# A change to a kernel

A Trainium2 kernel in Tile for eight cores. Each change is traced through the code before it is run; then its result is given, and at the end why.

## The inputs

From the reference program:

~~~python
D_MODEL = 2048
BATCH = 1
SEQ = 256
DEPTH = 1
HEAD_DIM = 128
MIX_WIDTH = D_MODEL
GDN_WIDTH = MIX_WIDTH // 2
MOBA_WIDTH = MIX_WIDTH - GDN_WIDTH
GDN_HEADS = GDN_WIDTH // HEAD_DIM
MOBA_HEADS = MOBA_WIDTH // HEAD_DIM
CONV_WIDTH = 4
GDN_CHUNK = 64
MOBA_BLOCK = 256
MOBA_TOPK = 3
MOBA_QCHUNK = 16
MEM_LEN = 256
MEM_HEADS = 4
MEM_WIDTH = MEM_HEADS * HEAD_DIM
D_FF = 4 * D_MODEL
NORM_EPS = 1e-6
IN_SPLITS = (GDN_WIDTH, GDN_WIDTH, GDN_WIDTH, GDN_WIDTH, GDN_HEADS, GDN_HEADS,
             MOBA_WIDTH, MOBA_WIDTH, MOBA_WIDTH)
IN_WIDTH = sum(IN_SPLITS)
kernel_name = 'hybrid_gdn_moba_block'
F32 = jnp.float32
_drawn_inputs = setup_float32
def setup_float32(seed: int = 0) -> dict:
    key = jax.random.key(0)
    ks = jax.random.split(key, 24)
    nrm = lambda kk, shape, fan_in: jax.random.normal(kk, shape, F32) * fan_in ** -0.5
    gain = lambda kk, n: 1.0 + 0.02 * jax.random.normal(kk, (DEPTH, n), F32)
    dt = jnp.exp(jax.random.uniform(ks[5], (DEPTH, GDN_HEADS), F32, np.log(1e-3), np.log(1e-1)))
    return {
        'x': jax.random.normal(ks[0], (BATCH, SEQ, D_MODEL), F32),
        'mem': jax.random.normal(ks[1], (BATCH, MEM_LEN, D_MODEL), F32),
        'pre_mix_norm': gain(ks[2], D_MODEL),
        'w_in': nrm(ks[3], (DEPTH, D_MODEL, IN_WIDTH), D_MODEL),
        'conv_w': nrm(ks[4], (DEPTH, CONV_WIDTH, 3 * GDN_WIDTH), CONV_WIDTH),
        'a_log': jnp.log(jax.random.uniform(ks[6], (DEPTH, GDN_HEADS), F32, 1.0, 16.0)),
        'dt_bias': dt + jnp.log(-jnp.expm1(-dt)),
        'gdn_norm_w': gain(ks[7], HEAD_DIM),
        'w_out': nrm(ks[8], (DEPTH, MIX_WIDTH, D_MODEL), MIX_WIDTH),
        'post_mix_norm': gain(ks[9], D_MODEL),
        'pre_mem_norm': gain(ks[10], D_MODEL),
        'mem_kv_norm': gain(ks[11], D_MODEL),
        'w_mq': nrm(ks[12], (DEPTH, D_MODEL, MEM_WIDTH), D_MODEL),
        'w_mk': nrm(ks[13], (DEPTH, D_MODEL, MEM_WIDTH), D_MODEL),
        'w_mv': nrm(ks[14], (DEPTH, D_MODEL, MEM_WIDTH), D_MODEL),
        'w_mo': nrm(ks[15], (DEPTH, MEM_WIDTH, D_MODEL), MEM_WIDTH),
        'post_mem_norm': gain(ks[16], D_MODEL),
        'pre_mlp_norm': gain(ks[17], D_MODEL),
        'w_up': nrm(ks[18], (DEPTH, D_MODEL, D_FF), D_MODEL),
        'w_down': nrm(ks[19], (DEPTH, D_FF, D_MODEL), D_FF),
        'post_mlp_norm': gain(ks[20], D_MODEL),
    }
def setup_float32(seed=0):
    import zlib
    import numpy as np
    out = dict(_drawn_inputs(seed))
    spreads = {}
    factors = {'gdn_norm_w': 4.431,
     'post_mix_norm': 3.825,
     'pre_mem_norm': 4.91,
     'mem_kv_norm': 3.389,
     'post_mem_norm': 45.393,
     'pre_mlp_norm': 51.857,
     'post_mlp_norm': 86.044}
    for name, (base, spread) in spreads.items():
        noise = np.random.default_rng([zlib.crc32(name.encode()), seed]).standard_normal(out[name].shape)
        drawn = base * np.exp(spread * noise) if base else spread * noise
        out[name] = __import__('jax').numpy.asarray(drawn.astype(out[name].dtype))
    for name, factor in factors.items():
        out[name] = (out[name] * factor).astype(out[name].dtype)
    return out
def setup_inputs():
    return {k: jnp.asarray(v).astype(jnp.bfloat16) for k, v in setup_float32(0).items()}
~~~

## The kernel

This version passes the check below. Parts that the changes do not touch are left out, as marked.

~~~python
import ml_dtypes
import numpy as np
import concourse.bass as bass
from concourse import mybir
F32 = mybir.dt.float32
BF = mybir.dt.bfloat16
HF = mybir.dt.float16
ACT = mybir.ActivationFunctionType
ALU = mybir.AluOpType
AX = mybir.AxisListType
S8 = ("core_a", "core_b", "hbm")
EPS = 1e-6
NEG = -1e30
D = 2048
T = 256
def input_shard_spec():
    return {
        "mem": (None, "hbm", None),
        "w_mk": (None, None, ("core_a", "core_b")),
        "w_mv": (None, None, ("core_a", "core_b")),
        "w_up": (None, None, S8),
        "w_down": (None, S8, None),
    }
class Bank:
    def __init__(self, make):
        self.make, self.tile, self.left, self.free_at, self.prev = make, None, 0, None, None
    def __getitem__(self, k):
        if self.tile is None:
            self.tile = self.make()
        return self.tile[k]
class Sched:
    LAT = {"P": 0.2, "A": 0.15, "V": 0.15, "G": 0.15, "X": 0.0}
    def __init__(self, t0):
        self.ops, self.wr, self.t0 = [], {}, t0
    def op(self, eng, dur, fn, r=(), w=(), ps=(), need=1, at=0.0):
        o = dict(i=len(self.ops), eng=eng, dur=dur, fn=fn, deps=[], ps=list(ps), need=need, at=at, succ=[])
        for t in r:
            assert t in self.wr, t
            for d in self.wr[t]:
                if d not in o["deps"]:
                    o["deps"].append(d)
        for t in w:
            self.wr.setdefault(t, []).append(o["i"])
        for b in o["ps"]:
            b.left += 1
            if eng == "P":
                if b.prev is not None and b.prev not in o["deps"]:
                    o["deps"].append(b.prev)
                b.prev = o["i"]
        for d in o["deps"]:
            self.ops[d]["succ"].append(o["i"])
        self.ops.append(o)
        return o
    def arrive(self, tok, at):
        self.op("X", 0.0, None, w=[tok], at=at)
    def run(self):
        ops = self.ops
        for o in reversed(ops):
            o["cp"] = o["dur"] + max([ops[x]["cp"] + self.LAT[o["eng"]] for x in o["succ"]], default=0.0)
        nd = [len(o["deps"]) for o in ops]
        ready = [o["i"] for o in ops if nd[o["i"]] == 0]
        free = {}
        banks = 8
        rel = []
        while ready:
            best = {}
            starts = {}
            for i in ready:
                o = ops[i]
                t = max(free.get(o["eng"], self.t0), o["at"]) if o["eng"] != "X" else o["at"]
                for d in o["deps"]:
                    p = ops[d]
                    lat = self.LAT[p["eng"]]
                    if p["eng"] == "P" and o["eng"] == "P":
                        lat = 0.0
                    t = max(t, p["end"] + lat)
                new = [b for b in o["ps"] if b.free_at is None and not getattr(b, "live", False)]
                if new:
                    live = sorted(rel)
                    tb = t
                    k = 0
                    avail = banks - sum(1 for x in live if x > tb)
                    while avail < o["need"] and k < len(live):
                        if live[k] > tb and live[k] != float("inf"):
                            tb = live[k]
                        avail = banks - sum(1 for x in live if x > tb)
                        k += 1
                    if avail < o["need"]:
                        continue
                    t = tb
                starts[i] = t
            assert starts, "no op can take a PSUM bank"
            tmin = min(starts.values())
            first = min((i for i in starts if starts[i] <= tmin + 1e-9), key=lambda i: -ops[i]["cp"])
            eng = ops[first]["eng"]
            i = max((i for i in starts if ops[i]["eng"] == eng and starts[i] <= tmin + 0.03), key=lambda i: ops[i]["cp"])
            o = ops[i]
            o["start"] = starts[i]
            o["end"] = o["start"] + o["dur"]
            if eng != "X":
                free[eng] = o["end"] if eng != "V" and eng != "A" else o["end"] + 0.01
            for b in o["ps"]:
                if not getattr(b, "live", False):
                    b.live = True
                    b.slot = len(rel)
                    rel.append(float("inf"))
                b.left -= 1
                b.last = max(getattr(b, "last", 0.0), o["end"])
                if b.left == 0:
                    rel[b.slot] = b.last + 0.2
            if o["fn"] is not None:
                o["fn"]()
            ready.remove(i)
            for x in o["succ"]:
                nd[x] -= 1
                if nd[x] == 0:
                    ready.append(x)
        assert all("end" in o for o in ops)
def _consts():
    i = np.arange(128)
# ... lines 121 to 126 left out
    def neg(mask):
        return np.where(mask, 0.0, NEG).astype(np.float32)
# ... lines 129 to 138 left out
def _pack(d, dt):
    off, parts, n = {}, [], 0
    for k, v in d.items():
        off[k] = (n, v.shape[1])
        parts.append(v)
        n += v.shape[1]
    return off, np.ascontiguousarray(np.concatenate(parts, axis=1).astype(dt)), n
def kernel(tc, ins, outs):
    nc = tc.nc
    PE, DVE, SC, PL, SP = nc.tensor, nc.vector, nc.scalar, nc.gpsimd, nc.sync
    ET = mybir.EngineType
# ... lines 150 to 153 left out
    foff, farr, fn = _pack(ffd, np.float32)
# ... lines 155 to 163 left out
        nc.allow_non_contiguous_dma(reason="small loads"),
    ):
        def ps(shape=(128, 512), dt=F32):
            return psp.tile(list(shape), dt, tag="ps", name="pst")
        def sb(shape, dt, name, **kw):
            return pool.tile(list(shape), dt, name=name, tag=kw.pop("tag", name), **kw)
        SC.preload_act_table_set("natural_log_exp_and_others")
        epst = sb([128, 1], F32, "epst")
        PL.memset(epst[:], EPS)
        def rsq(dst, src, scale=1.0):
            SC.activation(dst, src, ACT.Ln, bias=epst[:, 0:1], scale=scale)
            SC.activation(dst, dst, ACT.Exp, scale=-0.5)
        def sigm(dst, src, nscale):
            SC.activation(dst, src, ACT.Exp, scale=nscale)
            SC.activation(dst, dst, ACT.Ln, bias=1.0)
            SC.activation(dst, dst, ACT.Exp, scale=-1.0)
        pid = SP.partition_id()
        pida = SC.partition_id()
        wup = sb([128, 16, 1024], BF, "wup")
        wupf = wup[:].rearrange("p k c -> p (k c)").bitcast(F32)
        ntemp = [0]
        def tf(n=256):
            ntemp[0] += n
            assert ntemp[0] <= 6656
            return wupf[:, 8192 - ntemp[0]:8192 - ntemp[0] + n]
        def tfh(*shape):
            n = int(np.prod(shape))
            t = tf(n // 2).bitcast(HF)
            return t.rearrange("p (a b) -> p a b", b=shape[-1]) if len(shape) > 1 else t
        paced = []
        def wload(out, in_, depth=3):
            i = SP.dma_start(out=out, in_=in_)
            if len(paced) >= depth:
                tc.add_manual_dep(i.ins, paced[-depth].ins.name, mybir.DependencyInfo(
                    mybir.DependencyClass.Sync, mybir.DependencyReason.DATA), reason="pace")
            paced.append(i)
            return i
        x_sb = sb([128, 2, D], BF, "x_sb", tag="xm")
        xv = ins["x"][0].rearrange("(j p) d -> p j d", p=128)
        wrow = sb([16, 128], BF, "wrow")
        crow = sb([12, 128], BF, "crow")
        cbh = sb([128, bn + hn], BF, "cbh")
# ... lines 206 to 209 left out
        hdr = sb([128, 9], F32, "hdr")
        wi = ins["w_in"][0].rearrange("(k p) c -> p k c", p=128)
        win = sb([128, 7, 16, 128], BF, "win", tag="big1")
        order = [("k", 1024), ("v", 2048), ("q", 0), ("mk", 5136), ("mq", 4112), ("z", 3072), ("mv", 6160)]
        W = {nm: win[:, gi] for gi, (nm, off) in enumerate(order)}
        offs = dict(order)
        def load_w(nm):
            SP.dma_start(out=W[nm], in_=wi[:, :, bass.ds(pid * 128 + offs[nm], 128)])
        SC.dma_start(out=wrow[:], in_=ins["pre_mix_norm"][0].rearrange("(k p) -> k p", p=128))
        SC.dma_start(out=crow[:], in_=ins["conv_w"][0].rearrange("t (g c) -> g t c", g=3)[:, :, bass.ds(pida * 128, 128)])
        for qd in range(4):
            SP.dma_start(out=x_sb[:, :, 512 * qd:512 * (qd + 1)], in_=xv[:, :, 512 * qd:512 * (qd + 1)])
        SP.dma_start(out=w16[:], in_=wi[:, :, 4096:4112])
        load_w("k")
        SC.dma_start(out=hdr[:], in_=hd_d[bass.ds(pida, 1), :].broadcast_to([128, 9]))
        SC.dma_start(out=hsc[:, 0:1], in_=ins["a_log"][0:1, bass.ds(pida, 1)].broadcast_to([128, 1]))
        SC.dma_start(out=hsc[:, 1:2], in_=ins["dt_bias"][0:1, bass.ds(pida, 1)].broadcast_to([128, 1]))
        SP.dma_start(out=cbh[:], in_=cb_d[:])
        load_w("v")
        load_w("q")
        load_w("mk")
        gnw = sb([128, 1], BF, "gnw")
        SP.dma_start(out=gnw[:], in_=ins["gdn_norm_w"][0].rearrange("(p o) -> p o", o=1))
        load_w("mq")
        load_w("z")
        wout = sb([128, 2, D], BF, "wout")
        wload(wout[:, 0], ins["w_out"][0][bass.ds(pid * 128, 128), :])
        load_w("mv")
        wload(wout[:, 1], ins["w_out"][0][bass.ds(pid * 128 + 1024, 128), :])
        cf = sb([128, fn], F32, "cf")
        SP.dma_start(out=cf[:], in_=cf_d[:])
        xo = sb([128, 512], BF, "xo")
        nw = {}
        xr = ins["x"][0].rearrange("(h t) d -> h t d", h=2)
        def load_norm(nm):
            t = sb([128, 512], BF, nm)
            SP.dma_start(out=t[:], in_=ins[nm][0:1, :].rearrange("o (c f) -> c o f", f=512).broadcast_to([4, 32, 512]))
            nw[nm] = t
        memw = sb([128, 2, D], BF, "memw", tag="xm")
        mem_sb = memw[:, 0]
        wload(mem_sb, ins["mem"][0])
        kvw = sb([128, 16], BF, "kvw")
        SP.dma_start(out=kvw[:], in_=ins["mem_kv_norm"][0].rearrange("(p k) -> p k", k=16))
        wmk = memw[:, 1].rearrange("p (k c) -> p k c", c=128)
        wload(wmk, ins["w_mk"][0].rearrange("(p k) c -> p k c", k=16))
        wmv = sb([128, 16, 128], BF, "wmv")
        wload(wmv[:], ins["w_mv"][0].rearrange("(p k) c -> p k c", k=16))
        for ch in range(4):
            SP.dma_start(out=xo[32 * ch:32 * ch + 32, :], in_=xr[:, bass.ds(pid * 16, 16), 512 * ch:512 * ch + 512])
        load_norm("post_mix_norm")
        load_norm("pre_mem_norm")
        wmem = sb([128, 2, 4 * D], BF, "wmem")
        wmq = wmem[:, 0].rearrange("p (k c) -> p k c", c=512)
        for i in range(4):
            wload(wmq[:, 4 * i:4 * i + 4], ins["w_mq"][0].rearrange("(k p) c -> p k c", p=128)[:, 4 * i:4 * i + 4])
        wmo = wmem[:, 1].rearrange("p (k c) -> p k c", c=D)
        for i in range(4):
            wload(wmo[:, i], ins["w_mo"][0][128 * i:128 * i + 128, :])
        load_norm("post_mem_norm")
        load_norm("pre_mlp_norm")
        def load_up():
            for i in (0, 2, 4, 6, 1, 3, 5, 7):
                wload(wup[:, 2 * i:2 * i + 2], ins["w_up"][0].rearrange("(k p) c -> p k c", p=128)[:, 2 * i:2 * i + 2])
        def load_dn(a, b):
            for i in range(a, b):
                wload(wdn[i], ins["w_down"][0][128 * i:128 * i + 128, :])
        wdnt = sb([128, 8, D], BF, "wdnt", tag="big1")
        wdn = [wdnt[:, i] for i in range(8)]
        load_norm("post_mlp_norm")
        def CB(nm):
            o, n = boff[nm]
            return cb[:, o:o + n]
        def CF(nm):
            o, n = foff[nm]
            return cf[:, o:o + n]
        def CH(nm):
            o, n = hoff[nm]
            return chf[:, o:o + n]
        kv_all = sb([128, 8, 256], HF, "kv_all")
        r1 = sb([128, 2, D], HF, "r1")
        h3_all = sb([128, 2, 8, 256], BF, "h3_all")
        r2 = r1[:].bitcast(BF)
        o_all = h3_all
        cc_ctx = tc.collective(
            replica_groups=[list(range(8))],
            shared_outs=[kv_all[:], r1[:], h3_all[:]],
            sems=sem_n,
        )
        cc = cc_ctx.__enter__()
        sems = list(cc.sems)
        idt = sb([128, 128], BF, "ident")
        PL.memset(idt[:], 0.0)
        PL.affine_select(out=idt[:], in_=idt[:], pattern=[[-1, 128]], compare_op=ALU.not_equal, fill=1.0, base=0, channel_multiplier=1)
        ident = idt[:]
# ... lines 304 to 311 left out
        PL.affine_select(out=trif[:], in_=onef[:], pattern=[[1, 128]], compare_op=ALU.is_ge, fill=0.0, base=0, channel_multiplier=-1)
# ... lines 313 to 321 left out
        S = Sched(9.5)
        op = S.op
        def bank(shape=(128, 512), dt=F32):
            return Bank(lambda: ps(shape, dt))
        def dP(n, f32=False):
            return max(0.03, n * 0.00052) * (4 if f32 else 1)
        def dV(n):
            return 0.07 + n / 960.0
        def dA(n):
            return 0.07 + n / 1150.0
        def mm(o, l, rh, n, rd, wt, pb, start=True, stop=True, f32=False, need=1, tp=None):
            kw = {} if tp is None else {"tile_position": tp}
            op("P", dP(n, f32), lambda: PE.matmul(o(), l(), rh(), start=start, stop=stop, **kw), r=rd, w=[wt], ps=[pb], need=need)
        def act(dst, src, func, n, rd, wt, pb=(), **kw):
            op("A", dA(n), lambda: SC.activation(dst(), src(), func, **kw), r=rd, w=[wt], ps=pb)
        def rsq_op(dst, src, n, rd, wt, pb=(), scale=1.0):
            op("A", dA(n), lambda: SC.activation(dst, src(), ACT.Ln, bias=epst[:, 0:1], scale=scale), r=rd, w=[wt + "_ln"], ps=pb)
            op("A", dA(n), lambda: SC.activation(dst, dst, ACT.Exp, scale=-0.5), r=[wt + "_ln"], w=[wt])
        def sigm_op(dst, src, nscale, n, rd, wt, pb=()):
            op("A", dA(n), lambda: SC.activation(dst, src(), ACT.Exp, scale=nscale), r=rd, w=[wt + "_e"], ps=pb)
            op("A", dA(n), lambda: SC.activation(dst, dst, ACT.Ln, bias=1.0), r=[wt + "_e"], w=[wt + "_l"])
            op("A", dA(n), lambda: SC.activation(dst, dst, ACT.Exp, scale=-1.0), r=[wt + "_l"], w=[wt])
        def ve(fn, n, rd, wt, pb=()):
            op("V", dV(n), fn, r=rd, w=[wt], ps=pb)
        for tok, at in (("ident", 10.6), ("identf", 11.5), ("wrow", 11.4), ("x0", 11.5), ("x1", 12.3), ("x2", 13.1), ("x3", 13.9), ("crow", 13.5),
                        ("w16", 15.0), ("Wk", 17.9), ("hsc", 17.0), ("hdr", 17.0), ("cbh", 19.0), ("Wv", 21.9), ("Wq", 24.8), ("Wmk", 27.8), ("gnw", 28.0),
                        ("Wmq", 30.7), ("Wz", 33.6), ("wout0", 35.2), ("Wmv", 38.1), ("wout1", 39.7), ("cf", 40.0), ("mem", 41.6), ("kvw", 41.7), ("wmk", 43.2),
                        ("wmv", 44.8), ("xo", 46.5), ("n1", 46.5), ("n2", 46.8), ("wmq", 54.0), ("wmo", 60.0), ("n3", 60.0), ("n4", 60.0)):
            S.arrive(tok, at)
        wcol = sb([128, 28], F32, "wcol")
        b_w, b_c = bank((128, 1024), BF), bank((128, 1024), BF)
        op("P", 0.03, lambda: PE.transpose(b_w[:, 0:16], wrow[:], ident[0:16, 0:16]), r=["wrow", "ident"], w=["pw"], ps=[b_w])
        ve(lambda: DVE.tensor_copy(wcol[:, 0:16], b_w[:, 0:16]), 16, ["pw"], "wcol", [b_w])
        op("P", 0.03, lambda: PE.transpose(b_c[:, 0:12], crow[:], ident[0:12, 0:12]), r=["crow", "ident"], w=["pc_"], ps=[b_c])
        ve(lambda: DVE.tensor_copy(wcol[:, 16:28], b_c[:, 0:12]), 12, ["pc_"], "ccol", [b_c])
        diag = {}
        for gi, nm in ((1, "k"), (2, "v"), (0, "q")):
            diag[nm] = sb([128, 4, 128], HF, "diag_" + nm)
            for tap in range(4):
                op("G", 0.574, lambda nm=nm, gi=gi, tap=tap: PL.tensor_scalar(
                    diag[nm][:, tap], identh, wcol[:, 16 + 4 * gi + tap:17 + 4 * gi + tap], None, ALU.mult), r=["ccol"], w=["diag_" + nm])
        xT = sb([128, 16, T], HF, "xT", tag="send")
# ... lines 364 to 366 left out
        for qd in range(4):
            b = bank((128, 4, T), BF)
            for k4 in range(4):
                for j in range(2):
                    op("P", 0.07, lambda b=b, k4=k4, j=j, kt=4 * qd + k4: PE.transpose(
                        b[:, k4, 128 * j:128 * j + 128], x_sb[:, j, 128 * kt:128 * kt + 128], ident), r=["x%d" % qd, "ident"], w=["pt%d" % qd], ps=[b])
            if qd % 2 == 0:
                op("V", 1.14, lambda b=b, qd=qd: DVE.tensor_tensor(
# ... lines 375 to 385 left out
        XT = ["xT0", "xT1", "xT2", "xT3"]
# ... lines 387 to 394 left out
        def proj(nm):
            b = bank()
            for kt in range(16):
                op("P", dP(256), lambda b=b, kt=kt: PE.matmul(b[:, 0:T], W[nm][:, kt, :], xT[:, kt, :], start=(kt == 0), stop=(kt == 15)),
                   r=["W" + nm, "xT%d" % (kt // 4)], w=["pj_" + nm], ps=[b], need=1 if nm == "k" else 3)
            return b
# ... lines 401 to 431 left out
        R = tf(512).rearrange("p (a b c) -> p a b c", a=2, b=2)
# ... lines 433 to 459 left out
        def raw_op(nm, b):
            ve(lambda: DVE.tensor_tensor(raws[nm][:, 3:3 + T], b[:, 0:T], rbc[:], ALU.mult), 256, ["pj_" + nm, "rbc"], "raw_" + nm, [b])
        def silu_norm(nm, b, dst, scale):
            raw_op(nm, b)
            bc = bank()
# ... lines 465 to 479 left out
        for j in range(2):
# ... lines 481 to 484 left out
            MU = sb([128, 2, 128], HF, "MU%d" % j)
            C = sb([128, 4, 128], HF, "C%d" % j)
# ... lines 487 to 515 left out
        for j in range(2):
            ve(lambda j=j: DVE.tensor_scalar(vb[j][:], sv[:, 128 * j:128 * j + 128], beta[:, j:j + 1], None, ALU.mult), 64, ["sv", "beta"], "vb%d" % j)
        def evac(j, dst, src, n, rd, wt, b, scale=None):
            if j == 0:
                if scale is None:
                    ve(lambda: DVE.tensor_copy(dst, src()), n, rd, wt, [b])
                else:
                    ve(lambda: DVE.tensor_scalar(dst, src(), scale, None, ALU.mult), n, rd, wt, [b])
            else:
                act(lambda: dst, src, ACT.Copy, n, rd, wt, [b], scale=1.0 if scale is None else scale)
        def fl(t):
            return t.rearrange("p a b -> p (a b)")
        TT = []
        for j in range(2):
            MU, X0, C = MUs[j], X0s[j], Cs[j]
            J = str(j)
# ... lines 532 to 553 left out
            for lv in range(4):
                b = bank()
                mm(lambda b=b: b[:, 0:128], lambda C=C, lv=lv: C[:, lv], lambda Dt=Dt: Dt[:, 0], 128, ["C" + J, "D%d" % lv + J], "pY%d" % lv + J, b)
                Y = tfh(128)
# ... lines 558 to 560 left out
                def dstep(b=b, Dt=Dt, Y=Y, n=n, lv=lv):
                    PE.matmul(b[:, 0:128], Dt[:, 1], Y, start=False, stop=(lv == 3))
                    if lv < 3:
                        PE.matmul(b[:, 128:256], Y, Dt[:, 1], start=False, stop=True)
# ... lines 565 to 573 left out
        AT = [sb([128, 128], HF, "AT%d" % j) for j in range(2)]
# ... lines 575 to 589 left out
        PT = sb([128, 3, 128], HF, "PT")
# ... lines 591 to 620 left out
        ve(lambda b=b: DVE.tensor_copy(vn0[:], b[:, 0:128]), 128, ["pu"], "vn0", [b])
        b = bank()
        mm(lambda b=b: b[:, 0:128], lambda: kbg[1][:], lambda: TT[1][:, 0], 128, ["D41", "kbg1"], "pwT", b)
        act(lambda: nwT[:], lambda b=b: b[:, 0:128], ACT.Copy, 128, ["pwT"], "nwT", [b], scale=-1.0)
        b = bank()
        mm(lambda b=b: b[:, 0:128], lambda: ktl[0][:], lambda: vn0[:], 128, ["vn0", "ktl0"], "pS", b)
        ve(lambda b=b: DVE.tensor_copy(S1[:], b[:, 0:128]), 128, ["pS"], "S1", [b])
        b = bank()
        mm(lambda b=b: b[:, 0:128], lambda: TT[1][:, 0], lambda: vb[1][:], 128, ["D41", "vb1"], "pv1a", b, stop=False)
        mm(lambda b=b: b[:, 0:128], lambda: nwT[:], lambda: S1[:], 128, ["pv1a", "nwT", "S1"], "pv1", b, start=False)
        ve(lambda b=b: DVE.tensor_copy(vn1[:], b[:, 0:128]), 128, ["pv1"], "vn1", [b])
        b_o = bank()
        mm(lambda: b_o[:, 0:128], lambda: vn0[:], lambda: AT[0][:], 128, ["vn0", "AT0"], "po0", b_o)
        mm(lambda: b_o[:, 128:256], lambda: S1[:], lambda: qg[:], 128, ["S1", "qg", "po0"], "po1a", b_o, stop=False)
        mm(lambda: b_o[:, 128:256], lambda: vn1[:], lambda: AT[1][:], 128, ["po1a", "vn1", "AT1"], "po", b_o, start=False)
        sqo = sb([128, T], BF, "sq_o")
        act(lambda: sqo[:], lambda: b_o[:, 0:T], ACT.Square, 256, ["po"], "sqo", [b_o], scale=128.0 ** -0.5)
        b = bank()
        mm(lambda b=b: b[:, 0:T], lambda: onesh[:], lambda: sqo[:], 256, ["sqo"], "pno", b)
        rno, on = tf(), tf()
        rsq_op(rno, lambda b=b: b[:, 0:T], 256, ["pno"], "rno", [b])
        ve(lambda: DVE.tensor_tensor(on, b_o[:, 0:T], zr, ALU.mult), 256, ["po", "zg"], "on", [b_o])
        yT = sb([128, 2, T], HF, "yT", tag="junk2")
        ve(lambda: DVE.tensor_tensor(yT[:, 0], on, rno, ALU.mult), 256, ["on", "rno", "ssr"], "yT0")
        mv = sb([128, 2, 128], HF, "mv")
        for j in range(2):
            b = bank()
            for kt in range(16):
                mm(lambda b=b: b[:, 0:128], lambda j=j, kt=kt: xT[:, kt, 128 * j:128 * j + 128], lambda kt=kt: W["mv"][:, kt, :], 128, ["Wmv"] + XT, "pmv%d" % j, b,
                   start=(kt == 0), stop=(kt == 15), need=2)
            if j == 0:
                act(lambda: mv[:, 0], lambda b=b: b[:, 0:128], ACT.Copy, 128, ["pmv0", "rstd"], "mv0", [b], scale=rstd[:, 0:1])
            else:
                ve(lambda b=b: DVE.tensor_scalar(mv[:, 1], b[:, 0:128], rstd[:, 1:2], None, ALU.mult), 128, ["pmv1", "rstd"], "mv1", [b])
        b = bank()
        mm(lambda b=b: b[:, 0:128], lambda: mv[:, 0], lambda: PT[:, 0], 128, ["mv0", "PT0"], "pmo0", b)
        act(lambda: yT[:, 1, 0:128], lambda b=b: b[:, 0:128], ACT.Copy, 128, ["pmo0", "ssr"], "yT10", [b])
        b = bank()
        mm(lambda b=b: b[:, 0:128], lambda: mv[:, 0], lambda: PT[:, 1], 128, ["mv0", "PT1"], "pmo1a", b, stop=False)
        mm(lambda b=b: b[:, 0:128], lambda: mv[:, 1], lambda: PT[:, 2], 128, ["mv1", "pmo1a"], "pmo1", b, start=False)
        ve(lambda b=b: DVE.tensor_copy(yT[:, 1, 128:256], b[:, 0:128]), 128, ["pmo1", "ssr"], "yT11", [b])
        hold = {}
        def mix_ev(h, ch, b):
            if ch == 0 and h == 0:
                hold["mixp"] = sb([128, 2, D], HF, "mixp", tag="send")
            dst = hold["mixp"][:, h, 512 * ch:512 * ch + 512]
            if ch % 2 == 0:
                DVE.tensor_copy(dst, b[:, :])
            else:
                SC.activation(dst, b[:, :], ACT.Copy)
        def mix_send(h):
            inc = cc.remote_dma_broadcast_einops(r1[:, h, :], hold["mixp"][:, h, :], remote_sem=sems[1 + h], rearrange="R (S a) c -> S (R a) c")
            cc.wait_inc(sems[1 + h], inc, acquire=[r1[:, h, :]])
        ALLP = ["pj_" + nm for nm in ("k", "v", "q", "mk", "mq", "z")] + ["pmv0", "pmv1", "pg_0", "pg_1"]
        for h in range(2):
            for ch in range(4):
                b = bank()
                mm(lambda b=b: b[:, :], lambda h=h: yT[:, 0, 128 * h:128 * h + 128], lambda ch=ch: wout[:, 0, 512 * ch:512 * ch + 512], 512,
                   ["yT0", "wout0"] + (["yT11"] if h else []), "pm%d%da" % (h, ch), b, stop=False, need=4 if h == 0 else 1)
                mm(lambda b=b: b[:, :], lambda h=h: yT[:, 1, 128 * h:128 * h + 128], lambda ch=ch: wout[:, 1, 512 * ch:512 * ch + 512], 512,
                   ["yT1%d" % h, "wout1", "pm%d%da" % (h, ch)], "pm%d%d" % (h, ch), b, start=False)
                op("V" if ch % 2 == 0 else "A", 0.6 if ch % 2 == 0 else 0.5, lambda h=h, ch=ch, b=b: mix_ev(h, ch, b),
                   r=["pm%d%d" % (h, ch)] + ALLP + (["mx_first"] if (h, ch) != (0, 0) else []), w=["mix%d" % h] + (["mx_first"] if (h, ch) == (0, 0) else []), ps=[b])
            op("X", 0.1, lambda h=h: mix_send(h), r=["mix%d" % h] + (["sent0"] if h else []), w=["sent%d" % h])
            op("X", 2.6, None, r=["sent%d" % h], w=["r1_%d" % h])
        op("X", 0.1, load_up, r=["yT0", "yT11"], w=["lup"])
        op("X", 0.1, lambda: load_dn(0, 5), r=["lup"], w=["ldn"])
        msq = sb([128, 4], F32, "msq")
        for qd in range(4):
            if qd % 2 == 0:
                op("A", 0.63, lambda qd=qd: SC.activation(junk[:], mem_sb[:, 512 * qd:512 * qd + 512], ACT.Square, accum_out=msq[:, qd:qd + 1]), r=["mem", "ssr"], w=["msq"])
            else:
                op("V", 0.73, lambda qd=qd: DVE.scalar_tensor_tensor(
                    junkm[:], mem_sb[:, 512 * qd:512 * qd + 512], 1.0, mem_sb[:, 512 * qd:512 * qd + 512], ALU.mult, ALU.mult, accum_out=msq[:, qd:qd + 1]), r=["mem", "ssr"], w=["msq"])
        junkm = sb([128, 512], BF, "junkm")
        mrs = sb([128, 1], F32, "mrs")
        ve(lambda: DVE.tensor_reduce(mrs[:], msq[:], AX.X, ALU.add), 4, ["msq"], "mrs0")
# ... lines 698 to 702 left out
        for q4 in range(4):
            b = bank()
            for k4 in range(4):
                mm(lambda b=b, k4=k4: b[:, 128 * k4:128 * k4 + 128], lambda k=4 * q4 + k4: mem_v[:, k, :], lambda: mdg[:], 128, ["mdg", "mem"], "pmt%d" % q4, b, need=4)
            ve(lambda b=b, q4=q4: DVE.tensor_tensor(
                memT[:, 4 * q4:4 * q4 + 4], b[:, :].rearrange("p (a b) -> p a b", b=128),
# ... lines 709 to 711 left out
        for kt in range(16):
            mm(lambda: bK[:, 0:128], lambda kt=kt: wmk[:, kt, :], lambda kt=kt: memT[:, kt, :], 128, ["memT%d" % (kt // 4), "wmk"], "pK", bK, start=(kt == 0), stop=(kt == 15), need=3)
        for kt in range(16):
            mm(lambda: bV[:, 0:128], lambda kt=kt: memT[:, kt, :], lambda kt=kt: wmv[:, kt, :], 128, ["memT%d" % (kt // 4), "wmv"], "pV", bV, start=(kt == 0), stop=(kt == 15), need=3)
        act(lambda: kv[:, 0:128], lambda: bK[:, 0:128], ACT.Copy, 128, ["pK"], "kv", [bK])
        ve(lambda: DVE.tensor_copy(kv[:, 128:256], bV[:, 0:128]), 128, ["pV"], "kv", [bV])
        def kv_send():
            inc = cc.remote_dma_broadcast_einops(kv_all[:], kv[:], remote_sem=sems[0], repeat="R p c -> S p R c")
            cc.wait_inc(sems[0], inc, acquire=[kv_all[:]])
        op("X", 0.1, kv_send, r=["kv", "sent0", "sent1"], w=["kvs"])
        op("X", 2.6, None, r=["kvs"], w=["kv_all"])
        def norm_chain(nm, src, rd, pb=(), scale=1.0, via="A"):
            ss = sb([128, 1], F32, "ss_" + nm)
            op("A", 0.6, lambda: SC.activation(junk[:], src(), ACT.Square, scale=D ** -0.5, accum_out=ss[:]), r=rd, w=["ss_" + nm], ps=pb)
            b = bank()
            mm(lambda: b[:, 0:1], lambda: CF("chsum"), lambda: ss[:], 1, ["ss_" + nm, "cf"], "pss_" + nm, b, f32=True)
            r_ = sb([128, 1], F32, "rr_" + nm)
            rsq_op(r_[:], lambda: b[:, 0:1], 1, ["pss_" + nm], "rr_" + nm, [b], scale)
            return r_
        def own_sum_ops(nm, src, toks):
            b = bank()
            for h in range(2):
                for ch in range(4):
                    op("P", 0.07, lambda b=b, h=h, ch=ch: PE.matmul(
                        b[32 * ch:32 * ch + 32, :], CH("sel%d" % h), src[:, h, 512 * ch:512 * ch + 512], start=(h == 0), stop=(h == 1), tile_position=(0, 32 * ch)),
                        r=[toks[h], "cbh"] + (["ps_%s0" % nm] if h else []), w=["ps_%s%d" % (nm, h)], ps=[b], need=2)
            return b
        def halves(fn, n, rd, wt, pb=()):
            for a in range(2):
                ve(lambda a=a: fn(slice(256 * a, 256 * a + 256)), n // 2, [x + ("_%d" % a if x.endswith("!") else "") for x in rd], wt + "!_%d" % a, pb)
# ... lines 742 to 797 left out
        ve(lambda b=b: DVE.tensor_copy(mpT[:], b[:, 0:256]), 256, ["pmpT"], "mpT", [b])
# ... lines 799 to 807 left out
        def wmo_mm():
            for hd in range(4):
                for ch in range(4):
                    PE.matmul(b2[32 * ch:32 * ch + 32, :], oT[:, 32 * hd:32 * hd + 32], wmo[:, hd, 512 * ch:512 * ch + 512],
                              start=(hd == 0), stop=(hd == 3), tile_position=(0, 32 * ch))
        op("P", 1.72, wmo_mm, r=["oT", "wmo"], w=["pca"], ps=[b2])
        x1w = sb([128, 512], F32, "x1w")
        ve(lambda: DVE.tensor_tensor(w3, nw["post_mem_norm"][:], nw["pre_mlp_norm"][:], ALU.mult), 512, ["n3", "n4"], "w3")
        ve(lambda: DVE.tensor_tensor(x1w[:], x1[:], nw["pre_mlp_norm"][:], ALU.mult), 512, ["x1", "n4"], "x1w")
        rc = norm_chain("c", lambda: b2[:, :], ["pca"], [b2])
        h3 = sb([128, 512], BF, "h3")
        halves(lambda c: DVE.scalar_tensor_tensor(h3f[:, c], b2[:, c], rc[:, 0:1], w3[:, c], ALU.mult, ALU.mult), 512, ["rr_c", "w3"], "h3f", [b2])
        halves(lambda c: DVE.tensor_tensor(h3[:, c], h3f[:, c], x1w[:, c], ALU.add), 512, ["h3f!", "x1w"], "h3")
        h3T = sb([128, 512], BF, "h3T")
        def h3_send(a):
            inc = cc.remote_dma_broadcast_einops(h3_all[:, a], h3T[:, 256 * a:256 * a + 256], remote_sem=sems[3 + a], repeat="R p c -> S p R c")
            cc.wait_inc(sems[3 + a], inc, acquire=[h3_all[:, a]])
        for a in range(2):
            b = bank((128, 256), BF)
            for f in range(2):
                fb = 2 * a + f
                op("P", 0.07, lambda b=b, f=f, fb=fb: PE.transpose(b[:, 128 * f:128 * f + 128], h3[:, 128 * fb:128 * fb + 128], ident), r=["h3!_%d" % a], w=["ph3T%d" % a], ps=[b])
            if a == 0:
                act(lambda: h3T[:, 0:256], lambda b=b: b[:, :], ACT.Copy, 256, ["ph3T0"], "h3T0", [b])
            else:
                ve(lambda b=b: DVE.tensor_copy(h3T[:, 256:512], b[:, :]), 256, ["ph3T1"], "h3T1", [b])
            op("X", 0.1, lambda a=a: h3_send(a), r=["h3T%d" % a] + (["hs0"] if a else []), w=["hs%d" % a])
        op("X", 0.1, lambda: load_dn(5, 8), r=["h3!_0", "h3!_1", "ldn"], w=["ldn2"])
        x2 = sb([128, 512], F32, "x2", tag="da2")
        ve(lambda: DVE.scalar_tensor_tensor(x2[:], b2[:, :], rc[:, 0:1], nw["post_mem_norm"][:], ALU.mult, ALU.mult), 512, ["rr_c", "n3", "ph3T1"], "x2a", [b2])
        ve(lambda: DVE.tensor_tensor(x2[:], x2[:], x1[:], ALU.add), 512, ["x2a", "x1"], "x2")
        r3 = norm_chain("3", lambda: x2[:], ["x2"])
        S.run()
        r3s = sb([128, 2], F32, "r3s")
        DVE.tensor_tensor(r3s[:, 0:1], r3[:], r3[:], ALU.mult)
        DVE.tensor_tensor(r3s[:, 1:2], r3s[:, 0:1], r3s[:, 0:1], ALU.mult)
        wfin = sb([128, 512], F32, "wfin", tag="x1w")
# ... lines 845 to 849 left out
        for a in range(2):
            for mt in range(8):
                for chn in range(4):
                    for f in range(2):
                        kt = 4 * chn + 2 * a + f
                        PE.matmul(up[mt][:, 0:T], wup[:, kt, 128 * mt:128 * mt + 128], hv[:, a, :, f, chn, :],
                                  start=(a == 0 and chn == 0 and f == 0), stop=(a == 1 and chn == 3 and f == 1))
                if a == 1:
                    rl = rls[:, mt % 2]
                    SC.activation(rl, up[mt][:, 0:T], ACT.Relu)
                    DVE.tensor_tensor(
                        actT[:, mt].rearrange("p h r t -> p r h t"),
                        rl.rearrange("p (r h t) -> p r h t", r=8, h=2), rl.rearrange("p (r h t) -> p r h t", r=8, h=2), ALU.mult)
        fp = sb([128, 2, D], BF, "fp", tag="send")
        def f_ev(h, ch, p):
            dst = fp[:, h, 512 * ch:512 * ch + 512]
            if ch % 2 == 0:
                DVE.tensor_copy(dst, p[:])
            else:
                SC.activation(dst, p[:], ACT.Copy)
        def f_send(h, c0, c1, sem):
            inc = cc.remote_dma_broadcast_einops(r2[:, h, c0:c1], fp[:, h, c0:c1], remote_sem=sem, rearrange="R (S a) c -> S (R a) c")
            cc.wait_inc(sem, inc, acquire=[r2[:, h, c0:c1]])
        dn = [ps() for _ in range(4)]
        for mt in range(8):
            for ch in range(4):
                PE.matmul(dn[ch][:], actT[:, mt, 0].rearrange("p r t -> p (r t)"), wdn[mt][:, 512 * ch:512 * ch + 512], start=(mt == 0), stop=(mt == 7))
        for ch in range(4):
            f_ev(0, ch, dn[ch])
        f_send(0, 0, D, sems[5])
        for ch in range(4):
# ... lines 881 to 892 left out
        ssf = sb([128, 1], F32, "ssf")
        SC.activation(junk[:], pf[:], ACT.Square, scale=D ** -0.5, accum_out=ssf[:])
        pcs = ps()
        PE.matmul(pcs[:, 0:1], CF("chsum"), ssf[:], start=True, stop=True)
        rf = sb([128, 1], F32, "rf")
        rsq(rf[:], pcs[:, 0:1], r3s[:, 1:2])
        x3f = sb([128, 512], F32, "x3f", tag="x1w2")
        x3 = sb([128, 512], BF, "x3", tag="h2")
        for a in range(2):
            c = slice(256 * a, 256 * a + 256)
            DVE.scalar_tensor_tensor(x3f[:, c], pf[:, c], rf[:, 0:1], wfin[:, c], ALU.mult, ALU.mult)
            DVE.tensor_tensor(x3[:, c], x3f[:, c], x2[:, c], ALU.add)
            inc = cc.remote_dma_broadcast_einops(o_all[:, a], x3[:, c], remote_sem=sems[8 + a], repeat="R p c -> S p R c")
            cc.wait_inc(sems[8 + a], inc, acquire=[o_all[:, a]])
        ms.__exit__(None, None, None)
        cc_ctx.__exit__(None, None, None)
        ov = out[0].rearrange("(h r t) d -> h t r d", h=2, r=8)
        n = 0
        for a in range(2):
            for ch in range(4):
                for h in range(2):
                    eng = SP if n % 2 == 0 else SC
                    n += 1
                    eng.dma_start(out=ov[h][:, :, 512 * ch + 256 * a:512 * ch + 256 * a + 256], in_=o_all[32 * ch + 16 * h:32 * ch + 16 * h + 16, a])
~~~

## The check

Each version is built for the chip and then run in the instruction-level simulator with its race detector on. The run must end, and the outputs must be finite and agree with the reference within bounds. A version can fail by a data race, a semaphore race, a deadlock, NaN or inf, wrong values, a read of memory that it has not written, or a refusal by the build. The simulator fills memory that was never written with NaN and refuses most reads of bytes that still belong to an earlier tile. Tile gives a tile its slot at its first write; tiles of one tag take their slots in the order in which the code first writes them, while other ready work may be reordered; a deadlock over slots is found when the kernel is built. The race detector takes semaphore waits and drains, with what follows from them, as order. Queue order serves between TensorE's matmuls and transposes, except in the row-tile case below; on another engine it does not order a compute instruction's write after an earlier compute instruction's read, whatever the distance. It also counts as data races, when nothing orders them, two engines on one PSUM bank and 32-partition quadrant, reads included; two matmuls from different row tiles of one tiling mode into one bank and quadrant; and two Pool instructions in which different Q7 cores both read or both write the same 16 partitions, the cores being counted from each operand's start partition. A wait on an engine's compute instruction covers its earlier compute instructions. Most reads of SBUF or PSUM bytes last written under another tensor's name are refused, padding included.

## Change 1, to the kernel above

~~~diff
--- before.py
+++ after.py
@@ -32,8 +32,8 @@
     LAT = {"P": 0.2, "A": 0.15, "V": 0.15, "G": 0.15, "X": 0.0}
     def __init__(self, t0):
         self.ops, self.wr, self.t0 = [], {}, t0
-    def op(self, eng, dur, fn, r=(), w=(), ps=(), need=1, at=0.0):
-        o = dict(i=len(self.ops), eng=eng, dur=dur, fn=fn, deps=[], ps=list(ps), need=need, at=at, succ=[])
+    def op(self, eng, dur, fn, r=(), w=(), ps=(), need=1, at=0.0, late=None):
+        o = dict(i=len(self.ops), eng=eng, dur=dur, fn=fn, deps=[], ps=list(ps), need=need, at=at, late=late, succ=[])
         for t in r:
             assert t in self.wr, t
             for d in self.wr[t]:
@@ -95,6 +95,8 @@
             eng = ops[first]["eng"]
             i = max((i for i in starts if ops[i]["eng"] == eng and starts[i] <= tmin + 0.03), key=lambda i: ops[i]["cp"])
             o = ops[i]
+            if o["late"] is not None and starts[i] > o["late"]:
+                o["dur"], o["fn"], o["eng"], eng = 0.0, None, "X", "X"
             o["start"] = starts[i]
             o["end"] = o["start"] + o["dur"]
             if eng != "X":
@@ -191,8 +193,13 @@
             t = tf(n // 2).bitcast(HF)
             return t.rearrange("p (a b) -> p a b", b=shape[-1]) if len(shape) > 1 else t
         paced = []
-        def wload(out, in_, depth=3):
+        def after(i, j):
+            tc.add_manual_dep(i.ins, j.ins.name, mybir.DependencyInfo(
+                mybir.DependencyClass.Sync, mybir.DependencyReason.DATA), reason="order")
+        def wload(out, in_, depth=3, gate=None):
             i = SP.dma_start(out=out, in_=in_)
+            if gate is not None:
+                after(i, gate)
             if len(paced) >= depth:
                 tc.add_manual_dep(i.ins, paced[-depth].ins.name, mybir.DependencyInfo(
                     mybir.DependencyClass.Sync, mybir.DependencyReason.DATA), reason="pace")
@@ -240,7 +247,6 @@
         SP.dma_start(out=cf[:], in_=cf_d[:])
         xo = sb([128, 512], BF, "xo")
         nw = {}
-        xr = ins["x"][0].rearrange("(h t) d -> h t d", h=2)
         def load_norm(nm):
             t = sb([128, 512], BF, nm)
             SP.dma_start(out=t[:], in_=ins[nm][0:1, :].rearrange("o (c f) -> c o f", f=512).broadcast_to([4, 32, 512]))
@@ -255,7 +261,7 @@
         wmv = sb([128, 16, 128], BF, "wmv")
         wload(wmv[:], ins["w_mv"][0].rearrange("(p k) c -> p k c", k=16))
         for ch in range(4):
-            SP.dma_start(out=xo[32 * ch:32 * ch + 32, :], in_=xr[:, bass.ds(pid * 16, 16), 512 * ch:512 * ch + 512])
+            SP.dma_start(out=xo[32 * ch:32 * ch + 32, :], in_=ins["x"][0][bass.ds(pid * 32, 32), 512 * ch:512 * ch + 512])
         load_norm("post_mix_norm")
         load_norm("pre_mem_norm")
         wmem = sb([128, 2, 4 * D], BF, "wmem")
@@ -263,13 +269,14 @@
         for i in range(4):
             wload(wmq[:, 4 * i:4 * i + 4], ins["w_mq"][0].rearrange("(k p) c -> p k c", p=128)[:, 4 * i:4 * i + 4])
         wmo = wmem[:, 1].rearrange("p (k c) -> p k c", c=D)
-        for i in range(4):
-            wload(wmo[:, i], ins["w_mo"][0][128 * i:128 * i + 128, :])
-        load_norm("post_mem_norm")
-        load_norm("pre_mlp_norm")
-        def load_up():
-            for i in (0, 2, 4, 6, 1, 3, 5, 7):
-                wload(wup[:, 2 * i:2 * i + 2], ins["w_up"][0].rearrange("(k p) c -> p k c", p=128)[:, 2 * i:2 * i + 2])
+        def load_mo(gate):
+            for i in range(4):
+                wload(wmo[:, i], ins["w_mo"][0][128 * i:128 * i + 128, :], gate=gate if i == 0 else None)
+            load_norm("post_mem_norm")
+            load_norm("pre_mlp_norm")
+        def load_up(ii, gate=None):
+            for i in ii:
+                wload(wup[:, 2 * i:2 * i + 2], ins["w_up"][0].rearrange("(k p) c -> p k c", p=128)[:, 2 * i:2 * i + 2], gate=gate if i == ii[0] else None)
         def load_dn(a, b):
             for i in range(a, b):
                 wload(wdn[i], ins["w_down"][0][128 * i:128 * i + 128, :])
@@ -346,8 +353,13 @@
         for tok, at in (("ident", 10.6), ("identf", 11.5), ("wrow", 11.4), ("x0", 11.5), ("x1", 12.3), ("x2", 13.1), ("x3", 13.9), ("crow", 13.5),
                         ("w16", 15.0), ("Wk", 17.9), ("hsc", 17.0), ("hdr", 17.0), ("cbh", 19.0), ("Wv", 21.9), ("Wq", 24.8), ("Wmk", 27.8), ("gnw", 28.0),
                         ("Wmq", 30.7), ("Wz", 33.6), ("wout0", 35.2), ("Wmv", 38.1), ("wout1", 39.7), ("cf", 40.0), ("mem", 41.6), ("kvw", 41.7), ("wmk", 43.2),
-                        ("wmv", 44.8), ("xo", 46.5), ("n1", 46.5), ("n2", 46.8), ("wmq", 54.0), ("wmo", 60.0), ("n3", 60.0), ("n4", 60.0)):
+                        ("wmv", 44.8), ("xo", 46.5), ("n1", 46.5), ("n2", 46.8), ("wmq", 54.0), ):
             S.arrive(tok, at)
+        b_d = bank()
+        for i in range(26):
+            op("P", 0.25, lambda: PE.matmul(b_d[:, 0:512], ident, cbz[:], start=True, stop=True), r=["ident"], w=["dummy"], ps=[b_d], at=10.6 + 0.26 * i, late=11.2 + 0.26 * i)
+        cbz = sb([128, 512], BF, "cbz")
+        PL.memset(cbz[:], 0.0)
         wcol = sb([128, 28], F32, "wcol")
         b_w, b_c = bank((128, 1024), BF), bank((128, 1024), BF)
         op("P", 0.03, lambda: PE.transpose(b_w[:, 0:16], wrow[:], ident[0:16, 0:16]), r=["wrow", "ident"], w=["pw"], ps=[b_w])
@@ -641,7 +653,9 @@
         rsq_op(rno, lambda b=b: b[:, 0:T], 256, ["pno"], "rno", [b])
         ve(lambda: DVE.tensor_tensor(on, b_o[:, 0:T], zr, ALU.mult), 256, ["po", "zg"], "on", [b_o])
         yT = sb([128, 2, T], HF, "yT", tag="junk2")
-        ve(lambda: DVE.tensor_tensor(yT[:, 0], on, rno, ALU.mult), 256, ["on", "rno", "ssr"], "yT0")
+        def yO(br):
+            return yT[:, br].rearrange("p (h s t) -> p s h t", s=8, h=2)
+        ve(lambda: DVE.tensor_tensor(yO(0), on.rearrange("p (s h t) -> p s h t", s=8, h=2), rno.rearrange("p (s h t) -> p s h t", s=8, h=2), ALU.mult), 256, ["on", "rno", "ssr"], "yT0")
         mv = sb([128, 2, 128], HF, "mv")
         for j in range(2):
             b = bank()
@@ -654,11 +668,11 @@
                 ve(lambda b=b: DVE.tensor_scalar(mv[:, 1], b[:, 0:128], rstd[:, 1:2], None, ALU.mult), 128, ["pmv1", "rstd"], "mv1", [b])
         b = bank()
         mm(lambda b=b: b[:, 0:128], lambda: mv[:, 0], lambda: PT[:, 0], 128, ["mv0", "PT0"], "pmo0", b)
-        act(lambda: yT[:, 1, 0:128], lambda b=b: b[:, 0:128], ACT.Copy, 128, ["pmo0", "ssr"], "yT10", [b])
+        act(lambda: yO(1)[:, 0:4], lambda b=b: b[:, 0:128].rearrange("p (s h t) -> p s h t", s=4, h=2), ACT.Copy, 128, ["pmo0", "ssr"], "yT10", [b])
         b = bank()
         mm(lambda b=b: b[:, 0:128], lambda: mv[:, 0], lambda: PT[:, 1], 128, ["mv0", "PT1"], "pmo1a", b, stop=False)
         mm(lambda b=b: b[:, 0:128], lambda: mv[:, 1], lambda: PT[:, 2], 128, ["mv1", "pmo1a"], "pmo1", b, start=False)
-        ve(lambda b=b: DVE.tensor_copy(yT[:, 1, 128:256], b[:, 0:128]), 128, ["pmo1", "ssr"], "yT11", [b])
+        ve(lambda b=b: DVE.tensor_copy(yO(1)[:, 4:8], b[:, 0:128].rearrange("p (s h t) -> p s h t", s=4, h=2)), 128, ["pmo1", "ssr"], "yT11", [b])
         hold = {}
         def mix_ev(h, ch, b):
             if ch == 0 and h == 0:
@@ -667,7 +681,7 @@
             if ch % 2 == 0:
                 DVE.tensor_copy(dst, b[:, :])
             else:
-                SC.activation(dst, b[:, :], ACT.Copy)
+                hold["ev%d" % h] = SC.activation(dst, b[:, :], ACT.Copy)
         def mix_send(h):
             inc = cc.remote_dma_broadcast_einops(r1[:, h, :], hold["mixp"][:, h, :], remote_sem=sems[1 + h], rearrange="R (S a) c -> S (R a) c")
             cc.wait_inc(sems[1 + h], inc, acquire=[r1[:, h, :]])
@@ -678,13 +692,13 @@
                 mm(lambda b=b: b[:, :], lambda h=h: yT[:, 0, 128 * h:128 * h + 128], lambda ch=ch: wout[:, 0, 512 * ch:512 * ch + 512], 512,
                    ["yT0", "wout0"] + (["yT11"] if h else []), "pm%d%da" % (h, ch), b, stop=False, need=4 if h == 0 else 1)
                 mm(lambda b=b: b[:, :], lambda h=h: yT[:, 1, 128 * h:128 * h + 128], lambda ch=ch: wout[:, 1, 512 * ch:512 * ch + 512], 512,
-                   ["yT1%d" % h, "wout1", "pm%d%da" % (h, ch)], "pm%d%d" % (h, ch), b, start=False)
+                   ["yT10", "yT11", "wout1", "pm%d%da" % (h, ch)], "pm%d%d" % (h, ch), b, start=False)
                 op("V" if ch % 2 == 0 else "A", 0.6 if ch % 2 == 0 else 0.5, lambda h=h, ch=ch, b=b: mix_ev(h, ch, b),
                    r=["pm%d%d" % (h, ch)] + ALLP + (["mx_first"] if (h, ch) != (0, 0) else []), w=["mix%d" % h] + (["mx_first"] if (h, ch) == (0, 0) else []), ps=[b])
             op("X", 0.1, lambda h=h: mix_send(h), r=["mix%d" % h] + (["sent0"] if h else []), w=["sent%d" % h])
             op("X", 2.6, None, r=["sent%d" % h], w=["r1_%d" % h])
-        op("X", 0.1, load_up, r=["yT0", "yT11"], w=["lup"])
-        op("X", 0.1, lambda: load_dn(0, 5), r=["lup"], w=["ldn"])
+        op("X", 0.1, lambda: load_mo(hold["ev1"]), r=["sent1"], w=["wmo", "n3", "n4"])
+        op("X", 0.1, lambda: load_up((0, 2, 4, 6)), r=["yT0", "yT10", "yT11", "wmo"], w=["lup"])
         msq = sb([128, 4], F32, "msq")
         for qd in range(4):
             if qd % 2 == 0:
@@ -830,9 +844,10 @@
             if a == 0:
                 act(lambda: h3T[:, 0:256], lambda b=b: b[:, :], ACT.Copy, 256, ["ph3T0"], "h3T0", [b])
             else:
-                ve(lambda b=b: DVE.tensor_copy(h3T[:, 256:512], b[:, :]), 256, ["ph3T1"], "h3T1", [b])
+                ve(lambda b=b: hold.__setitem__("h3e", DVE.tensor_copy(h3T[:, 256:512], b[:, :])), 256, ["ph3T1"], "h3T1", [b])
             op("X", 0.1, lambda a=a: h3_send(a), r=["h3T%d" % a] + (["hs0"] if a else []), w=["hs%d" % a])
-        op("X", 0.1, lambda: load_dn(5, 8), r=["h3!_0", "h3!_1", "ldn"], w=["ldn2"])
+        op("X", 0.1, lambda: load_up((1, 3, 5, 7), hold["h3e"]), r=["hs1", "lup"], w=["lup2"])
+        op("X", 0.1, lambda: load_dn(0, 8), r=["lup2"], w=["ldn2"])
         x2 = sb([128, 512], F32, "x2", tag="da2")
         ve(lambda: DVE.scalar_tensor_tensor(x2[:], b2[:, :], rc[:, 0:1], nw["post_mem_norm"][:], ALU.mult, ALU.mult), 512, ["rr_c", "n3", "ph3T1"], "x2a", [b2])
         ve(lambda: DVE.tensor_tensor(x2[:], x2[:], x1[:], ALU.add), 512, ["x2a", "x1"], "x2")
@@ -906,11 +921,9 @@
             cc.wait_inc(sems[8 + a], inc, acquire=[o_all[:, a]])
         ms.__exit__(None, None, None)
         cc_ctx.__exit__(None, None, None)
-        ov = out[0].rearrange("(h r t) d -> h t r d", h=2, r=8)
-        n = 0
+        ov = out[0].rearrange("(r q) d -> q r d", r=8)
         for a in range(2):
             for ch in range(4):
-                for h in range(2):
-                    eng = SP if n % 2 == 0 else SC
-                    n += 1
-                    eng.dma_start(out=ov[h][:, :, 512 * ch + 256 * a:512 * ch + 256 * a + 256], in_=o_all[32 * ch + 16 * h:32 * ch + 16 * h + 16, a])
+                eng = SP if ch % 2 == 0 else SC
+                c0 = 512 * ch + 256 * a
+                eng.dma_start(out=ov[:, :, c0:c0 + 256], in_=o_all[32 * ch:32 * ch + 32, a])
~~~

### Trace

1. The hunks in order.
   - `Sched.op` gains `late`; `run` turns an op that starts after `late` into a no-op on "X".
   - `after` is added, and `wload` gains `gate`.
   - `xr` goes; `xo` is loaded from rows `pid * 32` to `pid * 32 + 31`.
   - `load_mo(gate)` takes over the `wmo`, `n3` and `n4` loads; `load_up` takes an index list.
   - Three arrive tokens go. 26 dummy matmuls on bank `b_d` read the new `cbz` [128, 512] BF (1 KiB per partition).
   - `yT` is written through `yO`.
   - `hold["ev%d"]` and `hold["h3e"]` keep instructions.
   - `load_up` is split in two, and `load_dn(0, 8)` moves to the end.
   - The output is stored by 8 DMAs instead of 16.

2. `late`. A dropped op gets `fn = None`, `eng = "X"`, and the `if eng != "X"` line skips `free`. The bank loop still runs: `b.left -= 1`, and `live` is set once. `b_d.left` starts at 26 and reaches 0 whether ops run or drop, so `rel[b.slot]` becomes finite. If every op dropped, `Bank.__getitem__` would never make a tile, which is harmless. Dummy 0 has at 10.6 and late 11.2; dummy 13 has 13.98 and 14.58; dummy 25 has 17.1 and 17.7. Could the emission leave nine banks live? A bank counts as free only once `left == 0`, that is, after its last access has been emitted, so the eight-bank count still holds.

3. Dummy operands. `cbz` is bound after the lambdas are made, but they run in `S.run()`, and `PL.memset(cbz[:], 0.0)` is issued before that. `ident` is written by Pool earlier. Both operands are BF; output `b_d[:, 0:512]` is 512 fp32, one bank, as the Trainium skill's PSUM page permits. Each has start and stop set, so nothing accumulates. Nobody reads the result, so no second engine touches the bank while it is `b_d`. A later owner of the slot is ordered by Tile's release. Pool has no instruction waiting on PE before the memset, so PE's wait for it ends.

4. Token layout. Core s formerly owned tokens 128h + 16s + t; `xo` now takes 32s + 16h + t at row 32·ch + 16h + t. `yO(br)` views column 128h + 16s + t as [s, h, t], and the source splits as (s h t), index 32s + 16h + t. For s=0, h=1, t=0: token 16 goes to column 128. Middle, s=3, h=1, t=15: token 127 goes to column 191. Last, s=7, h=1, t=15: token 255 goes to column 255. `yO(1)[:, 0:4]` takes tokens 0 to 127 from `b[:, 0:128]` with s=4; `yO(1)[:, 4:8]` takes the rest, with s 4 to 7. The shapes are [128, 4, 2, 16] on both sides, partition in dim 0, legal for ScalarE and VectorE. `on` and `rno` are APs from `tf`, so `rearrange` applies.

5. Does a half of `yT` now get read before it is complete? Column block h=0 holds tokens from both `yT10` and `yT11`. The second matmul now lists `["yT10", "yT11", ...]`; the first reads only `yT[:, 0]`, written whole by `yT0`. The emission order therefore has the writes first, and Tile adds the waits.

6. Downstream. `rearrange="R (S a) c -> S (R a) c"` with a=16 sends rows 16s to 16s+15 of half h to core s: tokens 32s + 16h + t. The unchanged `sel%d` products add half h over source cores; their constants are in `_consts`, left out, but the same h/t row convention served the old `xo`, which had rows 16h + t too. So residual and mix agree. The MLP's (r h t) order is independent of which token each slot stands for. At the end `o_all[32 * ch + q, a, r]` is token 32r + q; `"(r q) d -> q r d"` with r=8 gives q=32, and `ov[:, :, c0:c0 + 256]` is [32, 8, 256], equal to `o_all[32 * ch:32 * ch + 32, a]`. Columns 512·ch + 256·a for ch 0 to 3 and a 0, 1 cover 2048. The stores are disjoint.

7. `load_mo`. It reads `sent1`, which needs all of `mix1`, so `hold["ev1"]` exists (set at odd ch of h=1). It writes `wmo`, `n3`, `n4`; `S.op` later finds those tokens, since this op is registered ahead of the next one that reads "wmo". `nw["post_mem_norm"]` and `nw["pre_mlp_norm"]` are looked up only inside lambdas on the printed lines (`w3`, `x1w`, `x2`), which depend on `n3`/`n4`. Lines 742 to 797 are partly unseen and not judged. `wmo_mm` depends on `wmo`.

8. Can the gates close a cycle? `after(i, j)` makes a load wait for an earlier-emitted ScalarE or VectorE copy, in the same argument order as the pacing edge. `ev1` needs `wout`, `yT` and PSUM, all fed by earlier SP loads. `h3e` needs `wmo`, `n3`, `n4`, `wmq`, `kv_all` and `r1`; the loads among them precede the gated load, because `lup2` needs `hs1`. Pacing points only backwards. No edge returns.

9. `wup` over the `tf` temporaries. The first four loads fill kt 0, 1, 4, 5, 8, 9, 12, 13, the second the other eight; together all 16. They run after `yT0`, `yT10`, `yT11` and `sent1`, later than before, so the last visible temporary readers `on` and `rno` are emitted first. Both names are views of one tile, so Tile orders the write after the reads.

10. `wdnt` shares `big1` with `win`. `load_dn(0, 8)` follows `lup2`, hence `hs1` and both halves of `h3`, the condition the removed `load_dn(5, 8)` carried. `hs1` also follows `sent1`, whose inputs include `ALLP`, so every projection read of `win` is emitted before `wdnt` is loaded. If unseen scratch lies in its upper rows, `h3` has consumed it by then. All eight loads are emitted before the down matmuls.

11. `hold["h3e"]` is set by `ve` for a=1; `h3_send(1)` reads `h3T1`, so the key exists when the second `load_up` runs. No semaphore count, target or `acquire` changes.

12. Weighing. No fault was found. The riskiest new access is the mixed-half read of `yT` for h=0, closed by `["yT10", "yT11", "wout1", ...]`; second is the late `wup` loading, closed by trace order before the up matmuls. The remaining doubt is in unseen lines and the added 1 KiB of SBUF, whose total cannot be formed. The forecast is that the version passes.

Verdict before the run: it passes the check (chance of passing: 86 in 100).

### Result

The version passed the check.

## Why change 1 passed

A near version deadlocked:

~~~text
concourse.bass_interp.DeadlockException: Deadlock detected!
Tile junkm_264 (needed by I-774, InstTensorScalarPtr from kernel.py::705) is waiting for a slot of tag 'junkm' (without tag= or offset=, a tile's tag is its name) of pool 'sb' (bufs=1); all of that tag's slots are held by cbz_194.
If the tiles on a line above must be live at the same time, raise bufs= for their tag or give some of them another tag.
Core 0, ins I-787, InstTensorReduce from kernel.py::607 deadlocked waiting for instruction I-774, InstTensorScalarPtr from kernel.py::705 to start in instruction I-787
[cut]
~~~

From that version to this one:

~~~diff
--- before.py
+++ after.py
@@ -33,6 +33,6 @@
     def __init__(self, t0):
         self.ops, self.wr, self.t0 = [], {}, t0
-    def op(self, eng, dur, fn, r=(), w=(), ps=(), need=1, at=0.0):
-        o = dict(i=len(self.ops), eng=eng, dur=dur, fn=fn, deps=[], ps=list(ps), need=need, at=at, succ=[])
+    def op(self, eng, dur, fn, r=(), w=(), ps=(), need=1, at=0.0, late=None):
+        o = dict(i=len(self.ops), eng=eng, dur=dur, fn=fn, deps=[], ps=list(ps), need=need, at=at, late=late, succ=[])
         for t in r:
             assert t in self.wr, t
@@ -96,4 +96,6 @@
             i = max((i for i in starts if ops[i]["eng"] == eng and starts[i] <= tmin + 0.03), key=lambda i: ops[i]["cp"])
             o = ops[i]
+            if o["late"] is not None and starts[i] > o["late"]:
+                o["dur"], o["fn"], o["eng"], eng = 0.0, None, "X", "X"
             o["start"] = starts[i]
             o["end"] = o["start"] + o["dur"]
@@ -356,6 +358,6 @@
         b_d = bank()
         for i in range(26):
-            op("P", 0.25, lambda: PE.matmul(b_d[:, 0:512], ident, cbz[:], start=True, stop=True), r=["ident"], w=["dummy"], ps=[b_d], at=10.6 + 0.26 * i)
-        cbz = sb([128, 512], BF, "cbz", tag="junkm")
+            op("P", 0.25, lambda: PE.matmul(b_d[:, 0:512], ident, cbz[:], start=True, stop=True), r=["ident"], w=["dummy"], ps=[b_d], at=10.6 + 0.26 * i, late=11.2 + 0.26 * i)
+        cbz = sb([128, 512], BF, "cbz")
         PL.memset(cbz[:], 0.0)
         wcol = sb([128, 28], F32, "wcol")
~~~

The easiest place to break is `cbz`, the operand of the 26 dummy matmuls. Two things on the printed lines keep it safe.

First, `cbz = sb([128, 512], BF, "cbz")` gives it a tag of its own, so no other tile waits for its slot. In the near version it had `tag="junkm"`. The message says `junkm_264`, needed by I-774, waits for that tag's slots (bufs=1), "all" held by `cbz_194`; I-787, a reduce, waits for I-774. The rule comes from the message: with one slot, the later tile's first write waits until the earlier tile is released, so after every dummy has read it.

Second, `late` bounds those reads. The last dummy has `at` 17.1, its successors are none, and its `cp` is only 0.25, so busy TensorE work can push it behind. Likely some dummies were emitted behind TensorE work that needs a VectorE result issued after I-774, closing the cycle; the cut message does not name that pair. Now a dummy starting after 17.7 at the latest is dropped, whereas the `junkm` ops need `mem`, set at 41.6.

Both changes came together and neither was run alone; the separate tag by itself takes away the wait that the message names, while `late` with the shared tag is untested. Dropping is clean: `b.left -= 1` still runs, so `b_d` is released in the model.

On a chip. No chip run of this version is shown, and a pass in the simulator leaves that open.

The trace in hindsight. Steps 2 and 3 decided it in part: step 2 shows that dropped dummies still release `b_d`, and step 3 that `cbz` is written before its reads. Neither asks whose slot `cbz` takes, which is what the near version broke.

Step 8 is false in "all fed by earlier SP loads": `crow`, `wrow`, `hdr` and `hsc`, on the path to `yT`, are loaded with `SC.dma_start`. Its conclusion stands, because those loads also come earlier.

Steps 6, 7, 9 and 10 rested partly on left-out lines. The result settles in the simulator the doubts about those lines, and it settles the one about SBUF space for the added 1 KiB.

To carry over. When filler instructions are added whose scheduler priority lets them slip, check which tag their operand's tile takes and whether the last filler read is sure to be emitted before the next tile of that tag is needed.
